# A change to a kernel

A Trainium2 kernel in raw Bass. Each change is traced through the code before it is run; then its result is given, and at the end why.

## The inputs

From the reference program:

~~~python
D_MODEL = 1024
BATCH = 1
SEQ = 1024
DEPTH = 2
RG_WIDTH = D_MODEL // 2
RG_BLOCKS = 8
RG_BLOCK = RG_WIDTH // RG_BLOCKS
CONV_WIDTH = 4
RG_C = 8.0
GLA_HEADS = 4
GLA_VDIM = D_MODEL // 2
GLA_KDIM = GLA_VDIM // 2
GLA_HK = GLA_KDIM // GLA_HEADS
GLA_HV = GLA_VDIM // GLA_HEADS
GLA_LOWRANK = 16
GLA_GATE_TAU = 16.0
GLA_CHUNK = 64
EVEN_IN = 2 * RG_WIDTH + 2 * GLA_KDIM + 2 * GLA_VDIM + GLA_LOWRANK
MIX_WIDTH = RG_WIDTH + GLA_VDIM
FOX_HEADS = 16
FOX_HD = D_MODEL // FOX_HEADS
FOX_BLOCK = 128
ODD_IN = 4 * D_MODEL + FOX_HEADS
D_FF = 4 * D_MODEL
N_EVEN = (DEPTH + 1) // 2
N_ODD = DEPTH // 2
ALPHA = (2 * DEPTH) ** 0.25
BETA = (8 * DEPTH) ** -0.25
LN_EPS = 1e-5
RMS_EPS = 1e-6
DEPTH_2 = 1
D_MIX = D_MODEL
D_A = D_MIX // 2
D_B = D_MIX - D_A
HEADS_A = 4
HEAD_DIM_A = D_A // HEADS_A
HEADS_B = 8
CHUNK = 128
CONV_B_WIDTH = 31
D_FF_2 = 2816
CONV_F_WIDTH = 3
D_IN = 2 * D_A + 2 * D_B
DEEPNORM_ALPHA = (2.0 * DEPTH_2) ** 0.25
_first_inputs = second_inputs
def setup_inputs(seed=0):
    out = dict(first_inputs(seed))
    for name, value in second_inputs(seed + 1).items():
        if name != "x":
            out[name + "_2"] = value
    return out
def setup_inputs(seed=0):
    import zlib
    import numpy as np
    out = dict(_drawn_inputs(seed))
    spreads = {}
    factors = {'ev_conv_b': 2.803,
     'ev_rg_ba': 44.453,
     'ev_rg_bx': 31.743,
     'ev_gla_w_up': 2.748,
     'ev_gla_b_up': 8.0,
     'ev_gla_norm_g': 6.141,
     'od_b_f': 32.28,
     'od_q_norm_g': 8.0,
     'od_k_norm_g': 8.0,
     'mlp_b1': 3.722,
     'mlp_b2': 2.675,
     'ln1_g_2': 2.69}
    for name, (base, spread) in spreads.items():
        noise = np.random.default_rng([zlib.crc32(name.encode()), seed]).standard_normal(out[name].shape)
        drawn = base * np.exp(spread * noise) if base else spread * noise
        out[name] = __import__('jax').numpy.asarray(drawn.astype(out[name].dtype))
    for name, factor in factors.items():
        out[name] = (out[name] * factor).astype(out[name].dtype)
    return out
~~~

## The kernel

This version passes the check below. Parts that the changes do not touch are left out, as marked.

~~~python
from contextlib import ExitStack, contextmanager
import numpy as np
import concourse.bass as bass
from concourse import mybir
F32 = mybir.dt.float32
F32R = mybir.dt.float32r
ALU = mybir.AluOpType
ACT = mybir.ActivationFunctionType
P = 128
D = 1024
SEQ = 1024
HALF = 512
# ... lines 13 to 27 left out
class Tally:
# ... lines 29 to 36 left out
    def wait_at(self, k):
# ... lines 38 to 41 left out
        elif self.per == 0:
# ... lines 43 to 84 left out
class Plan:
# ... lines 86 to 89 left out
        self.after = {}
        self.raw_last = {}
    def add(self, name, count, tiles, items, lead=0):
# ... lines 93 to 96 left out
        if items == 0:
            ph["first"] = []
            for j, (_, last, slot, _) in enumerate(tiles):
                before = last_by_slot.get(slot)
                if before is not None:
                    ph["first"].append(before)
                elif slot == 0:
                    ph["first"].append(("w_ready", self.tiles))
                else:
                    ph["first"].append(("gemm_done", self.slot_need.get(slot, 0)))
# ... lines 107 to 109 left out
            self.order.append(ph)
# ... lines 111 to 120 left out
        for j, (_, last, slot, _) in enumerate(tiles):
            before = self.slot_need.get(slot, 0) - self.items + lead
            if slot in last_by_slot:
                free.append(last_by_slot[slot] + 1)
                first.append(last_by_slot[slot] + 1)
            else:
                own = [t[1] for t in tiles if t[2] == slot][-1]
                free.append(own + 1 - items)
                first.append(before)
            last_by_slot[slot] = last
        for j in range(T):
            r = j % NRAW
            before = self.raw_last.get(r, -1) + 1 - self.tiles
            if j >= NRAW:
                raws.append(j - NRAW + 1)
            else:
                own = max(q for q in range(T) if q % NRAW == r)
                raws.append(max(before, own + 1 - T) if count > 1 else before)
        ph["free"], ph["first"], ph["raws"] = free, first, raws
        for slot, last in last_by_slot.items():
            self.slot_need[slot] = self.items + (count - 1) * items + last + 1
        self.items += count * items
        for j in range(T):
            self.raw_last[j % NRAW] = self.tiles + (count - 1) * T + j
        self.tiles += count * T
        self.phases[name] = ph
        self.order.append(ph)
    def claim(self, slots):
        for s in slots:
            self.slot_need[s + 1] = self.items
NSLOT, NRAW = 9, 2
RES_DVE = {1: 4, 2: 4, 3: 4, 4: 0, 5: 2}
RESID_STEPS = (1, 3, 5, 7)
FL_SLOT = 9
def res_dve(n):
    return sum(RES_DVE[i] for i in range(1, n + 1))
def res_pool(n):
    return NT + NT * n - res_dve(n)
def transposition_order():
    norm = lambda n: ([("u", n, 0, k) for k in range(NK)] + [("x", n, i) for i in range(4)] +
                      [("u", n, 1, k) for k in range(NK)])
    gate = lambda g: [("g", g, i) for i in range(2)]
    out = [("u", 0, h, k) for h in range(2) for k in range(NK)] + gate(0) + gate(1)
    out += norm(1) + norm(2) + gate(2) + gate(3) + norm(3) + norm(4)
    out += [("w", 0), ("s", 0)] + [(s, h, i) for h in range(2) for s in "cd" for i in range(4)] + norm(5)
    return out + [("x", 6, i) for i in range(4)]
BY_BLOCK = [[(4 * h + t, m) for t in range(4) for m in range(2)] for h in range(2)]
BY_COLUMN = [[(4 * h + t, m) for m in range(2) for t in range(4)] for h in range(2)]
ORDER0 = [0, 2, 1, 3]
AT0 = {u: i for i, u in enumerate([0, 1, 4, 5, 8, 9, 10, 11, 2, 3, 6, 7, 12, 13, 14, 15])}
# ... lines 171 to 178 stand in the diff
T_AT = {key: i for i, key in enumerate(transposition_order())}
T_BANK, T_BEFORE = [], []
for _i, _key in enumerate(transposition_order()):
    _low = _key[:2] in (("x", 2), ("g", 2)) or _key[:3] == ("u", 2, 1)
    if _key[:2] in (("c", 1), ("d", 1)):
        T_BANK.append(((0, 1, 4, 5) if _key[0] == "c" else (6, 7, 0, 1))[_key[2]])
    else:
        T_BANK.append((2 if _low else 5 if _key[:2] == ("g", 3) else 6) + _i % 2)
    T_BEFORE.append(([k for k, j in T_AT.items() if j < _i and T_BANK[j] == T_BANK[_i]] or [None])[-1])
def build(nc, A, out):
    ctx = ExitStack()
    with ctx:
        base = 16512
        end = nc.sbuf_usable_end
        def at(name, shape, offset, dt=F32):
            size = int(np.prod(shape[1:])) * 4
            assert offset + size <= end, (name, offset + size, end)
            return nc.alloc_sbuf_tensor_at(name, shape, dt, offset=offset)
        KB = 1024
        X = at("X", [P, NT, D], base)
        UH = at("UH", [P, NK, SEQ], base + 32 * KB, F32R)
        UL = at("UL", [P, NK, SEQ], base + 64 * KB, F32R)
        o = base + 96 * KB
        PV_W = 768
        names = {}
        def small(name, shape, dt=F32):
            nonlocal o
            t = at(name, shape, o, dt)
            names[name] = o
            o += (int(np.prod(shape[1:])) * 4 + 31) // 32 * 32
            return t
        PV = small("PV", [P, PV_W])
        VEC = small("VEC", [P, 29 * NK])
        MOD = small("MOD", [P, 4, 24])
        IDENT = small("IDENT", [P, P])
        ONES = small("ONES", [P, P])
        BLK = small("BLK", [P, P])
        MASKC = small("MASKC", [P, P])
        CS = small("CS", [P, NK])
        EPSL = small("EPSL", [P, 1])
        EPSR = small("EPSR", [P, 1])
        QKG = small("QKG", [P, 2])
# ... lines 221 to 232 left out
        WH.append(at("WHF", [P, P], scr[3] + 64 * KB, F32R))
        WL.append(at("WLF", [P, P], scr[3] + 64 * KB + 512, F32R))
        WR.append(at("WRF", [P, P], scr[3] + 64 * KB + 512))
        PS = nc.alloc_psum_tensor("PS", [P, 8 * HALF], F32)
        bank = lambda i, w=HALF: PS[:, i * HALF:i * HALF + w]
        sems = {}
        def S(name):
            if name not in sems:
                sems[name] = ctx.enter_context(nc.semaphore(name))
            return sems[name]
# ... lines 243 to 271 left out
        def tile_t(w, k0, starts):
            w_ = 256 // len(starts)
            return lambda it, r: [(view3(r, 4)[:, :, i * w_:(i + 1) * w_],
                                   w.rearrange("(k p) m -> p k m", p=P)[:, k0:k0 + 4, bass.ds(s(it), w_)])
                                  for i, s in enumerate(starts)]
        ev_in, ev_out = A["ev_w_in"][0], A["ev_w_out"][0]
        od_in, od_out = A["od_w_in"][0], A["od_w_out"][0]
        def plan_even():
# ... lines 280 to 283 left out
            plan.add("rg_first", 1, [(xr(0), 2, 0), (yr(0), 3, 1)], 8)
            plan.add("rg", 3, [(xr(1), 2, 0), (yr(1), 3, 1), (wo(0), 19, 2, row)], 24)
            plan.add("rg_last", 1, [(wo(3), 15, 0, row)], 16)
            q0, k0, v0, g0, z0 = 2 * RG, 2 * RG + 256, 2 * RG + 512, 2 * RG + 1024, 2 * RG + 1536
            slot = 0
            for p in range(2):
                I = 0
                tiles = []
                def t(src, last, gate=None):
                    nonlocal slot
                    tiles.append((src, last, slot % 3, gate))
# ... lines 295 to 311 left out
                plan.add(f"gla{p}", 1, tiles, I + 20)
        def plan_mlp(l):
            w1, w2 = A["mlp_w1"][l], A["mlp_w2"][l]
            tiles = []
            for i in range(4):
                tiles.append((tile_m(w1, lambda it, i=i: it * 512 + i * P), 12 + i, i))
            for t in range(2):
                gate = lambda r, t=t: (view3(r, 2), GROW[:, t * 512:(t + 1) * 512].unsqueeze(1).broadcast_to([P, 2, 512]))
                for q in range(2):
                    tiles.append((lambda it, r, q=q, t=t: [(view3(r, 2), rows2(w2, it * 4 + q * 2, 2, t * 512, 512))],
                                  16 + 4 * t + 3, 4 + 2 * t + q, gate))
            plan.add(f"mlp{l}", D_FF // 512, tiles, 24)
        odd_tiles, odd_at = [], {}
        def plan_odd():
            vg = lambda p: [lambda it, p=p: p * P + 2 * D, lambda it, p=p: p * P + 3 * D]
            def tile(name, p, src, last, gate=None):
                odd_at[name, p] = len(odd_tiles)
                slot = FL_SLOT if name == "fl" else (len(odd_tiles) + 1) % 4
                odd_tiles.append((src, last, slot, gate))
# ... lines 331 to 350 left out
            plan.add("odd", 1, odd_tiles, 0)
        def plan_spatial():
            w_in, w_out = A["w_in_2"], A["w_out_2"]
            tiles = []
            def tile(src, last):
                tiles.append((src, SP_AT[last], len(tiles) % 4))
            def rows(k0, mh, last):
                for k in (k0, k0 + 2):
                    tile(lambda it, r, k=k: [(view3(r, 2), rows2(w_out, k, 2, mh * 512, 512))], last)
# ... lines 360 to 369 left out
            for mh in range(2):
                rows(4, mh, ("y", 0, mh, 3))
            for mh in range(2):
                rows(0, mh, ("x", 1, mh, 3))
            for mh in range(2):
                rows(4, mh, ("y", 1, mh, 3))
            plan.add("sp", 1, tiles, len(SP_ITEMS))
        def plan_ffn():
# ... lines 378 to 382 left out
            plan.add("ffn", D_FF2 // 256, tiles, 24, lead=8)
# ... lines 384 to 471 left out
        VR, NMR = (at(n, [P, 16], s0 + 64640 + 64 * i) for i, n in enumerate(("VR", "NMR")))
        LBR, LBN = (at(n, [P, 4], s0 + 64768 + 32 * i) for i, n in enumerate(("LBR", "LBN")))
        BSX = [at(f"BSX{i}", [P, P], a) for i, a in enumerate((names["BLK"], names["MASKA"], names["IDENTR"], s0 + 64832))]
# ... lines 475 to 483 left out
        def _(pe):
# ... lines 485 to 500 left out
            def three(out, parts, signal=None):
                for i, (wh, wl, xh, xl) in enumerate(parts):
# ... lines 503 to 540 left out
            def out_item(b, tb, mh, parts, signal=None):
                o = PS[:, b * HALF:(b + 1) * HALF]
                x = slice((tb % 4) * P, (tb % 4 + 1) * P)
                for i, (wh, wl, xh, xl) in enumerate(parts):
# ... lines 545 to 548 left out
            def out_rows(rows, halves=(0, 1)):
                for h in halves:
                    for tb, mh in BY_BLOCK[h]:
                        c = slice(mh * HALF, (mh + 1) * HALF)
                        out_item(d_bank(), tb, mh, [(t[0][:, c], t[1][:, c], xh[:, half(h)], xl[:, half(h)])
                                                    for t, xh, xl in rows])
            def t_bank(key):
# ... lines 556 to 559 left out
                elif before is not None:
                    pe.wait_ge(S("t_free"), T_AT[before] + 1)
                return bank(T_BANK[i])
# ... lines 563 to 584 left out
            def ada_columns(sums, col):
                ada_sum.take()
                for i, s in enumerate(sums):
# ... lines 588 to 601 left out
            def mlp(l):
# ... lines 603 to 609 left out
                def down(quad, h, first, take=0):
                    banks = [d_bank() for _ in quad]
                    for q in range(2):
# ... lines 613 to 616 left out
                        for b, (tb, mh) in zip(banks, quad):
                            x = slice((tb % 4) * P, (tb % 4 + 1) * P)
                            t = tiles[4 + 2 * mh + q]
# ... lines 620 to 678 left out
            def even():
# ... lines 680 to 682 left out
                def xr_yr(ph, fresh=None):
                    t = []
                    for h in range(2):
                        for m in range(2):
                            if h == 0:
                                t.append(w_tile(ph, m))
# ... lines 689 to 799 left out
            def odd(fresh):
# ... lines 801 to 857 left out
                def fill(p, n, part):
                    if p > 7:
                        return
                    if n < 8 and n != 8:
                        if part == 0:
                            qk_piece(p, 2 * (n // 2), lo if n % 2 == 0 else hi)
                        elif n in (2, 4, 6):
                            sum_piece(p, n - 1)
                    elif n == 8:
# ... lines 867 to 889 left out
                def turn_probs(n):
# ... lines 891 to 894 left out
                    for s in range(tb + 1):
# ... lines 896 to 901 left out
                        elif s == tb:
# ... lines 903 to 922 left out
                def out_unit(p, i, banks=(7,)):
                    h = i // 8
                    tb, mh = BY_BLOCK[h][i % 8]
                    t = odd_tile("o", p)
                    c = slice(mh * HALF, (mh + 1) * HALF)
                    pe.wait_ge(S("od_ml"), 2 * p + h + 1)
                    pe.wait_ge(S("od_b7f"), 18 * p + 9 * h + max(1, i % 8 + 2 - len(banks)))
                    out_item(banks[i % len(banks)], tb, mh, [(t[0][:, c], t[1][:, c], MOH, MOL)], S("od_b7"))
# ... lines 931 to 969 left out
                        fill(p + 1, n, 1)
                        values(N)
                        if unit is not None:
                            out_unit(p - 1, unit + 1)
                odd_tile("o", 7)
                t_gate(3)
                turn_out(7, 0)
                pe.wait_ge(S("t_free"), T_AT["g", 3, 1] + 1)
                for i in range(8):
                    out_unit(7, i, (7, 4, 5, 6))
                turn_out(7, 1)
                for i in range(8, 16):
                    out_unit(7, i, (7, 4, 5, 6))
                pe.wait_ge(S("od_b7f"), 144)
                w_ready.skip(len(odd_tiles))
                t_u(3, 0, *range(NK))
            def spatial(fresh):
                ph, turn_w, turn_d = PH["sp"], [0], [0]
                def tile():
                    turn_w[0] += 1
                    return w_tile(ph, turn_w[0] - 1)
                def sp_d_bank():
                    d_free.take()
                    d_free.wait_at(2)
                    turn_d[0] += 1
                    return NA + (turn_d[0] - 1) % 2
                def t_conv(h, *ts):
                    if h:
                        a_free.wait_at(NA)
                    pe.wait_ge(S("sp_cx"), 4 * (h + 1))
                    for t in ts:
                        b = t_bank(("c", h, t))
                        for c in range(4):
                            mm = pe.transpose(b[:, c * P:(c + 1) * P], CX[:, c, t * P:(t + 1) * P], IDENT[:, :])
                        mm.then_inc(S("t_done"), 1)
                def t_back(h, *cs):
                    pe.wait_ge(S("lb_n"), h + 1)
                    for c in cs:
                        b = t_bank(("d", h, c))
                        for t in range(4):
                            mm = pe.transpose(b[:, t * P:(t + 1) * P], YT[:, t, c * P:(c + 1) * P], IDENT[:, :])
                        mm.then_inc(S("t_done"), 1)
                def mix(h):
                    pe.wait_ge(S("va_n"), h + 1)
                    for c in range(4):
                        b = sp_d_bank()
                        for t in range(4):
                            mm = pe.matmul(PS[:, b * HALF + t * P:b * HALF + (t + 1) * P],
                                           VS[:, 4 * h + t, c * P:(c + 1) * P], WST[:, c, :],
                                           start=(t == 0), stop=(t == 3), skip_group_check=True)
                        mm.then_inc(done, 1)
                def row_item(x, h, t, w, mh):
                    o = bank(sp_d_bank())
                    k = slice((4 * h + t) * P, (4 * h + t + 1) * P)
                    for c in range(4):
                        wh, wl = (i[:, (c % 2) * HALF:(c % 2 + 1) * HALF] for i in w[c // 2])
                        pe.matmul(o, x[:, c, k], wh, start=(c == 0), stop=False)
                        pe.matmul(o, x[:, 4 + c, k], wh, start=False, stop=False)
                        mm = pe.matmul(o, x[:, c, k], wl, start=False, stop=(c == 3))
                    mm.then_inc(done, 1)
                def t_mix():
                    pe.wait_ge(S("sp_in"), 16)
                    b = t_bank(("w", 0))
                    for hh in range(4):
                        mm = pe.transpose(b[:, hh * P:(hh + 1) * P], WSR[:, hh, :], IDENT[:, :])
                    mm.then_inc(S("t_done"), 1)
                def t_sums():
                    pe.wait_ge(S("wst_ready"), 1)
                    b = t_bank(("s", 0))
                    pe.matmul(b, ONES[:, :], WST[:, :, :].rearrange("p a b -> p (a b)"), start=True, stop=True)\
                        .then_inc(S("t_done"), 1)
                ag = {}
                d_free.wait_at(ND)
                for c0 in (0, 2):
                    for h in range(2):
                        for c in (c0, c0 + 1):
                            for m in range(2):
                                if h == 0:
                                    ag[m, c] = tile()
                                u_item(ag[m, c], h, fresh=fresh if c == m == 0 else None, b=sp_d_bank() if m else None)
                                i = 2 * c + m
                                if h == 0 and i == 0:
                                    t_rows(4, 0, 1)
                                elif h == 0 and i == 1:
                                    t_rows(4, 2, 3)
                                    t_u(4, 1, 0, 1)
                                elif h == 0 and i == 2:
                                    t_u(4, 1, 2, 3)
                                elif h == 0 and i == 3:
                                    t_u(4, 1, 4, 5, 6, 7)
                                    t_mix()
                        if (c0, h) == (0, 1):
                            t_sums()
                for c in range(4):
                    u_item(tile(), 0)
                pe.wait_ge(S("brow_in"), 16)
                v = []
                for p in range(2):
                    v.append((tile(), tile()))
                    for t in range(4):
                        token_item(*v[p], t, extra=BROW[0:1, 256 * p:256 * p + 256])
                for p in range(2):
                    for t in range(4, 8):
# ... lines 1073 to 1080 stand in the diff
                        t_back(0, 2 * c, 2 * c + 1)
                mix(1)
                pe.wait_ge(S("ys_ready"), 4)
                for mh in range(2):
# ... lines 1085 to 1090 stand in the diff
                    if h:
                        pe.wait_ge(S("sm_ready"), 8)
                    for mh in range(2):
                        if h == 0:
# ... lines 1095 to 1102 stand in the diff
                    for t in range(4):
                        row_item(UL, 1, t, w, mh)
                        i = 4 * mh + t
                        if 3 <= i < 7:
                            t_u(5, 0, 2 * i - 6, 2 * i - 5)
            def ffn(fresh):
                ph = PH["ffn"]
                slots = [(WH[t[2]], WL[t[2]]) for t in ph["tiles"]]
                def up(h, m, fresh=None):
                    if h == 0:
                        w_ready.take()
                    u_item(slots[m], h, fresh=fresh)
                def down_half(h, order):
                    h_ready.take(2)
                    if order == BY_BLOCK[h] and h == 0:
                        w_ready.take(2)
                    for i, (tb, mh) in enumerate(order):
                        if h == 0 and i % 4 == 0 and order == BY_COLUMN[0]:
                            w_ready.take()
                        t = slots[4 + mh]
                        out_item(d_bank(), tb, mh, [(t[0][:, k * HALF:(k + 1) * HALF], t[1][:, k * HALF:(k + 1) * HALF],
                                                     FH[:, k, half(h)], FL[:, k, half(h)]) for k in range(2)])
                up(0, 0, fresh)
                t_rows(5, 0, 1)
                up(0, 1)
                t_rows(5, 2, 3)
                t_u(5, 1, 0, 1)
                up(0, 2)
                t_u(5, 1, 2, 3)
                up(0, 3)
                t_u(5, 1, 4, 5, 6, 7)
                d_free.wait_at(ND)
                with rounds(pe, ph["count"] - 1, (w_ready, 6), (a_free, 8), (d_free, 16), (h_ready, 4)) as it:
                    for m in range(4):
# ... lines 1137 to 1154 left out
        def _(act):
# ... lines 1156 to 1179 left out
            def t_take(key):
                act.wait_ge(S("t_done"), T_AT[key] + 1)
                return bank(T_BANK[T_AT[key]])
# ... lines 1183 to 1208 left out
            for i, n in enumerate(("od_q_norm_g", "od_k_norm_g")):
# ... lines 1210 to 1387 left out
            def odd():
# ... lines 1389 to 1402 left out
                def evict(p, u):
# ... lines 1404 to 1412 left out
                    elif u % 2 == 0:
# ... lines 1414 to 1492 left out
                for p in range(8):
                    for n in range(16):
# ... lines 1495 to 1502 left out
                        elif n >= 9:
# ... lines 1504 to 1507 left out
                        elif n == 8:
# ... lines 1509 to 1529 left out
            def spatial():
# ... lines 1531 to 1544 left out
                def v_gelu(p, *ts):
                    for t in ts:
                        b = sp_bank(("v", p, t))
                        free(act.activation(VS[:, t, 256 * p:256 * p + 256], b[:, 0:256], ACT.Gelu))
                def v_std(h):
                    act.wait_ge(S("va_var"), h + 1)
                    act.activation(VR[:, :], MV[:, :, 1], ACT.Sqrt, bias=EPSL[:, :]).then_inc(S("va_std"), 1)
# ... lines 1552 to 1557 left out
                def conv_out(c0, h):
                    act.wait_ge(S("sp_tap"), CONV_B * (c0 + 4 * h + 2))
                    for c in (c0, c0 + 1):
                        act.activation(CX[:, c, :], bank(4 + c), ACT.Copy).then_inc(S("sp_cx"), 1)
# ... lines 1562 to 1582 left out
                        g, bb = pv("ln_b_g_2", c), pv("ln_b_b_2", c)
                        act.activation(UL[:, c, half(h)], b, ACT.Silu, bias=bb, scale=g)
                        act.activation(VS[:, c, :], b, ACT.Silu, bias=bb, scale=g)\
                            .then_inc(S("t_free"), 1)
                def round_mix(h):
                    for c in range(4):
                        act.wait_ge(S("sp_ty"), 4 * h + c + 1)
                        act.activation(UH[:, c, half(h)], UU[:, c, :], ACT.Copy).then_inc(S("smh"), 1)
                gates(0, 0)
                t_rows(4, 0, 1, 2, 3)
                t_u(4, 1, 0, 1)
                gates(1, 0)
                t_u(4, 1, 2, 3, 4, 5, 6, 7)
                act.activation(WST[:, :, :], t_take(("w", 0)).rearrange("p (h t) -> p h t", h=4), ACT.Copy)\
                    .then_inc(S("t_free"), 1)
                gates(0, 1)
                gates(1, 1)
                act.activation(TY[:, :, :], t_take(("s", 0)).rearrange("p (h t) -> p h t", h=4), ACT.Copy)\
                    .then_inc(S("t_free"), 1)
                gates(2, 0)
                gates(3, 0)
                gates(2, 1)
                gates(3, 1)
                u_gelu(0, 0)
                u_gelu(1, 0)
                conv_out(0, 0)
                u_gelu(2, 0)
                u_gelu(3, 0)
                act.wait_ge(S("x_ready"), res_pool(4))
                v_gelu(0, 0, 1, 2, 3)
                v_gelu(1, 0, 1)
                conv_out(2, 0)
                v_gelu(1, 2, 3)
                v_gelu(0, 4)
# ... lines 1617 to 1637 stand in the diff
                round_mix(1)
                conv_out(0, 1)
                conv_out(2, 1)
                conv_std(1)
                conv_apply(1)
                silus(1, 0, 1, 2, 3)
                gd.skip(len(SP_ITEMS))
                block_stds(0)
                t_u(5, 0, *range(NK))
            def ffn():
                fc = Tally(act, S("conv_ready"))
                fp = Tally(act, S("prod_ready"))
                block_stds(1)
                def evict(g, h, between={}):
                    for m in range(4):
                        b = a_bank()
                        if m == 0:
                            h_done.take(2)
                        ch = lambda n, r: PV[:, bass.ds(g * 2 + (pcol[n] + 44 * r + (m if m < 2 else 20 + m)), 1)]
                        act.activation(FZ[:, m, 2:2 + HALF], b, ACT.Copy)
                        free(act.activation(FY[:, m, :], b, ACT.Identity, bias=ch("conv_f_b_2", 0),
                                            scale=ch("conv_f_w_2", 2)))
                        for f, *args in between.get(m, []):
                            f(*args)
                    for m in range(2):
                        fc.take()
                        act.activation(FY[:, m, :], FY[:, m, :], ACT.Silu).then_inc(S("silu"), 1)
                    fc.skip(2)
                    for m in range(2):
                        fp.take()
                        act.activation(FH[:, m, half(h)], FY[:, m, :], ACT.Copy).then_inc(S("fh"), 1)
                evict(0, 0, {0: [(t_rows, 5, 0, 1)], 1: [(t_rows, 5, 2, 3), (t_u, 5, 1, 0, 1)], 2: [(t_u, 5, 1, 2, 3)],
                             3: [(t_u, 5, 1, 4, 5, 6, 7)]})
                with rounds(act, D_FF2 // 256 - 1, (gd, 24), (mine, 8), (h_done, 4), (fc, 8), (fp, 4)) as it:
                    evict(it, 1)
                    gd.skip(8)
                    evict(it + 1, 0)
                    gd.skip(8)
                evict(D_FF2 // 256 - 1, 1)
# ... lines 1677 to 1689 left out
        def _(dve):
# ... lines 1691 to 1705 left out
            def ada_add(out, w, k, signal=None):
# ... lines 1707 to 1709 left out
                else:
                    ins = dve.scalar_tensor_tensor(out=out, in0=w, scalar=c, in1=out, op0=ALU.mult, op1=ALU.add)
# ... lines 1712 to 1715 left out
            def add_x(order, between=None):
                for i, (tb, mh) in enumerate(order):
                    b = d_bank()
                    x = X[:, tb, half(mh)]
                    free(dve.tensor_tensor(x, b, x, ALU.add))
# ... lines 1721 to 1740 left out
            def ul(n, h, *ks):
                for k in ks:
                    dve.wait_ge(S("t_free"), T_AT["u", n, h, k] + 1)
                    dve.tensor_tensor(UL[:, k, half(h)], bank(T_BANK[T_AT["u", n, h, k]]),
                                      UH[:, k, half(h)].bitcast(F32), ALU.subtract).then_inc(S(f"u_ready{h}"), 1)
            def resid(n, *tbs):
                dve.wait_ge(S("t_free"), T_AT["x", n, 3] + 1)
                for t in tbs:
# ... lines 1749 to 1751 left out
                    dve.tensor_tensor(x, x, XB[n][:, :], ALU.add).then_inc(S("x_res"), 1)
# ... lines 1753 to 1762 left out
            def ln_vectors(n, mod, alpha, bias=None, gate=None):
# ... lines 1764 to 1766 left out
                if mod is not None:
                    tt(ug, g, MOD[:, mod, 8:16], ALU.mult)
                    tt(ub, b, MOD[:, mod, 8:16], ALU.mult)
                    tt(ub, ub, MOD[:, mod, 0:8], ALU.add)
                ts(xg, g, alpha, None, ALU.mult)
                ts(xb, b, alpha, None, ALU.mult)
                if bias is not None:
# ... lines 1774 to 1776 left out
                    tt(xb, xb, bias, ALU.add)
            def modulation(l, src, a=0, b=24):
                ad = pv("ada_b", 24 * l + a, b - a)
                tt(MOD[:, l, a:b], src, ad, ALU.add)
                lo = max(a, 8)
                ts(MOD[:, l, lo:b], MOD[:, l, lo:b], 1.0, None, ALU.add)
# ... lines 1783 to 1793 left out
            ts(u, le, 1.0, None, ALU.add)
# ... lines 1795 to 1798 left out
            tt(ll, ll, c, ALU.add)
# ... lines 1800 to 1816 left out
            def even():
                rga = Tally(dve, S("rg_a"))
                cch = Chain(dve, S("conv_chain"))
                def conv_and_gates(c):
                    pc = lambda n, j=0: PV[:, bass.ds(c + (pcol[n] + j), 1)]
                    for h in range(2):
                        af.take()
                        xc = XC[:, half(h)]
                        cch.done(dve.tensor_scalar(xc, XR[:, 3 + h * HALF:3 + h * HALF + HALF],
                                                   pc("ev_conv_w", 12), pc("ev_conv_b"), ALU.mult, ALU.add))
                        for k in range(2, -1, -1):
                            ins = dve.scalar_tensor_tensor(out=xc, in0=XR[:, k + h * HALF:k + h * HALF + HALF],
                                                           scalar=pc("ev_conv_w", 4 * k), in1=xc,
                                                           op0=ALU.mult, op1=ALU.add)
# ... lines 1831 to 1835 left out
                def lru():
                    rga.take()
                    cch.done(dve.tensor_tensor(HS[:, :], AA[:, :], AA[:, :], ALU.mult))
                    dve.scalar_tensor_tensor(out=TH[:, :], in0=HS[:, :], scalar=1.0, in1=TH[:, :],
                                             op0=ALU.add, op1=ALU.mult).then_inc(S("lru"), 1)
# ... lines 1841 to 1844 left out
                    cch.done(dve.tensor_tensor_scan(HS[:, :], AA[:, :], GI[:, :], 0.0, ALU.mult, ALU.add))
# ... lines 1846 to 1880 left out
                for p in range(2):
# ... lines 1882 to 1889 left out
                    for h in range(2):
                        chain.done(dve.tensor_tensor_scan(B[1][:, half(h)], CHM[:, :], B[0][:, half(h)], 0.0,
                                                          ALU.mult, ALU.add))
# ... lines 1893 to 1909 left out
                    for q in range(4):
                        banks = (d_bank(), d_bank())
                        for i in range(4):
# ... lines 1913 to 1917 left out
                            for hh in range(2):
                                r = slice(64 * hh, 64 * hh + 64)
                                ins = dve.scalar_tensor_tensor(
                                    out=STT_[r, n + 1, :], in0=STT_[r, n, :], scalar=DEC[r, n:n + 1],
                                    in1=banks[i % 2][r, (i // 2) * 256 + hh * P:(i // 2) * 256 + (hh + 1) * P],
                                    op0=ALU.mult, op1=ALU.add)
# ... lines 1924 to 2027 left out
            def odd():
# ... lines 2029 to 2041 left out
                def remainder(p, e):
# ... lines 2043 to 2045 left out
                    for i, (tl, t, th) in enumerate(((QL, QT, QH), (KL, KT, KH))):
# ... lines 2047 to 2049 left out
                def scores(N):
# ... lines 2051 to 2059 left out
                    dve.tensor_tensor_reduce(out=PR[N % 2][:, 0:w], in0=PS[:, 0:w],
                                             in1=NF[hh][:, 0:w], scale=1.0, scalar=-3.0e38, op0=ALU.add,
# ... lines 2062 to 2088 left out
                def out_unit(p, i, banks=(7,)):
                    h = i // 8
                    tb, mh = BY_BLOCK[h][i % 8]
# ... lines 2092 to 2094 left out
                    x = X[:, tb, half(mh)]
                    dve.tensor_tensor(x, bank(banks[i % len(banks)]), x, ALU.add).then_inc(S("od_b7f"), 1)
# ... lines 2097 to 2146 left out
            def spatial():
# ... lines 2148 to 2152 left out
                def product(c, h):
                    af.wait_at(SP_A["b", c, h] + 1)
                    y = YB[c][:, CONV_PAD + h * HALF:CONV_PAD + (h + 1) * HALF]
                    free(dve.scalar_tensor_tensor(out=y, in0=sp_bank(("a", c, h)), scalar=pv("b_in_2", 8 + c), in1=y,
                                                  op0=ALU.add, op1=ALU.mult))
                def conv(c0, h, between):
                    mine.wait_at(0)
                    for i in range(2 * CONV_B):
                        for f, *args in between.get(i, []):
                            f(*args)
                        if i >= 2:
                            dve.wait_ge(S("sp_tap"), taps[0] - 1)
                        elif h:
                            dve.wait_ge(S("sp_cx"), c0 + i + 1)
                        elif c0 and i == 0:
                            dve.wait_ge(S("t_free"), T_AT["s", 0] + 1)
                            dve.wait_ge(S("u_ready1"), NK * 5)
                        c, k = c0 + i % 2, CONV_PAD - i // 2
                        x = YB[c][:, k + h * HALF:k + (h + 1) * HALF]
                        w, y = pv("conv_b_w_2", 4 * k + c), bank(4 + c)
                        if i < 2:
                            ins = dve.tensor_scalar(y, x, w, pv("conv_b_b_2", c), ALU.mult, ALU.add)
                        else:
                            ins = dve.scalar_tensor_tensor(out=y, in0=x, scalar=w, in1=y, op0=ALU.mult, op1=ALU.add)
                        ins.then_inc(S("sp_tap"), 1)
                        taps[0] += 1
                def mask():
# ... lines 2180 to 2182 left out
                def mix_bias():
# ... lines 2184 to 2186 left out
                    for c in range(4):
                        ins = dve.scalar_tensor_tensor(out=BSX[c][:, :], in0=TY[:, c, :], scalar=vec("ab", 4)[:, c:c + 1],
                                                       in1=BSX[c][:, :], op0=ALU.mult, op1=ALU.add)
                    chain.done(ins)
                def v_stats(h, p):
# ... lines 2192 to 2206 left out
                def v_inverse(h):
                    inverse(VR[:, :], NMR[:, :], MV[:, :, 0], "va", h)
                def conv_inverse(h):
                    inverse(LBR[:, :], LBN[:, :], MVB[:, :, 0], "lb", h)
                def conv_stats(h):
                    for t in range(4):
# ... lines 2213 to 2217 left out
                        ins = dve.bn_stats(BSTB[:, t, :], bank(T_BANK[T_AT[key]]) if h else YT[:, t, :])
                    chain.done(ins)
                    for t in range(4):
                        ins = dve.bn_aggr(MVB[:, t, :], BSTB[:, t, :])
                    ins.then_inc(S("lb_var"), 1)
                def mixed(h, *cs):
                    for c in cs:
                        b = sp_bank(("m", c, h))
                        af.wait_at(SP_A["u", c, h] + 1)
                        if 4 * h + c:
                            dve.wait_ge(S("sp_ty"), 4 * h + c)
                        free(dve.scalar_tensor_tensor(out=TY[:, :, :], in0=b.rearrange("p (c t) -> p c t", c=4),
                                                      scalar=vec("ag", 4)[:, c:c + 1],
                                                      in1=BSX[c][:, :].unsqueeze(1).broadcast_to([P, 4, P]),
                                                      op0=ALU.mult, op1=ALU.add))
                        mine.wait_at(0)
                        dve.tensor_tensor(UU[:, c, :], UU[:, c, :], TY[:, :, :].rearrange("p a b -> p (a b)"), ALU.mult)\
                            .then_inc(S("sp_ty"), 1)
                def mix_low(h):
                    for c in range(4):
                        dve.wait_ge(S("smh"), 4 * h + c + 1)
                        dve.tensor_tensor(UH[:, 4 + c, half(h)], UU[:, c, :], UH[:, c, half(h)].bitcast(F32),
                                          ALU.subtract).then_inc(S("sm_ready"), 1)
                def silu_low(h, *cs):
                    for c in cs:
                        dve.wait_ge(S("t_free"), T_AT["d", h, c] + 1)
                        dve.tensor_tensor(UL[:, 4 + c, half(h)], VS[:, c, :], UL[:, c, half(h)].bitcast(F32),
                                          ALU.subtract).then_inc(S("ys_ready"), 1)
                def add(s, h, i):
                    mh, t = i // 4, i % 4
                    x = X[:, 4 * h + t, half(mh)]
                    free(dve.tensor_tensor(x, sp_bank((s, h, mh, t)), x, ALU.add))
                xhat(1)
                for c in range(4):
                    ins = dve.memset(YB[c][:, 0:CONV_PAD], 0.0)
                chain.done(ins)
                product(0, 0)
# ... lines 2255 to 2276 stand in the diff
                    if 4 <= i:
                        ul(5, 0, 2 * i - 8, 2 * i - 7)
                gd.skip(len(SP_ITEMS))
                af.skip(len(SP_A))
                stats(4, 5, 6, 7)
            def ffn():
                for m in range(4):
                    ins = dve.memset(FZ[:, m, 0:2], 0.0)
                chain.done(ins)
                silu, fh = Tally(dve, S("silu")), Tally(dve, S("fh"))
                fch = Chain(dve, S("ffn_chain"))
                conv = Tally(dve, S("conv_ready"))
                def gate_half(g, h, between={}):
                    gd.skip(4)
                    for m in range(4):
                        af.take()
                        w = lambda r: PV[:, bass.ds(g * 2 + (pcol["conv_f_w_2"] + 44 * r + (m if m < 2 else 20 + m)), 1)]
                        y = FY[:, m, :]
                        fch.done(dve.scalar_tensor_tensor(out=y, in0=FZ[:, m, 1:1 + HALF], scalar=w(1), in1=y,
                                                          op0=ALU.mult, op1=ALU.add))
                        dve.scalar_tensor_tensor(out=y, in0=FZ[:, m, 0:HALF], scalar=w(0), in1=y,
                                                 op0=ALU.mult, op1=ALU.add).then_inc(S("conv_ready"), 1)
                        conv.take()
                        if h == 0:
                            fch.done(dve.tensor_copy(FZ[:, m, 0:2], FZ[:, m, HALF:HALF + 2]))
                        else:
                            fch.done(dve.memset(FZ[:, m, 0:2], 0.0))
                        ul(5, 1, *between.get(m, []))
                def gate_tail(h, i):
                    m = i % 2
                    if i < 2:
                        silu.take()
                        dve.tensor_tensor(FY[:, m, :], FY[:, m, :], FY[:, 2 + m, :], ALU.mult)\
                            .then_inc(S("prod_ready"), 1)
# ... lines 2311 to 2314 left out
                def final(t):
# ... lines 2316 to 2320 left out
                    dve.scalar_tensor_tensor(out=x, in0=x, scalar=RS[:, t:t + 1], in1=XB[6][:, :],
                                             op0=ALU.mult, op1=ALU.add).then_inc(S("y_ready"), 1)
# ... lines 2323 to 2328 left out
                with rounds(dve, D_FF2 // 256 - 1, (gd, 24), (conv, 8), (mine, 16), (af, 8), (silu, 4), (fh, 4),
# ... lines 2330 to 2353 left out
        def _(sp):
# ... lines 2355 to 2369 left out
            for ph in plan.order:
# ... lines 2371 to 2380 left out
                def load(it):
                    for j, (src, _, _, _) in enumerate(ph["tiles"]):
# ... lines 2383 to 2386 left out
                        elif v > 0:
# ... lines 2388 to 2402 left out
        def _(pool):
# ... lines 2404 to 2421 left out
            def resid(n, first=None, count=NT):
                pool.wait_ge(S("t_free"), T_AT["x", n, 3] + 1)
                first = RES_DVE[n] if first is None else first
                for t in range(first, min(first + count, NT)):
# ... lines 2426 to 2429 left out
                    pool.tensor_tensor(x, x, XB[n][:, :], ALU.add).then_inc(S("x_ready"), 1)
# ... lines 2431 to 2434 left out
            for ph in plan.order:
                T = len(ph["tiles"])
                def split(it):
                    for j, (src, _, slot, gate) in enumerate(ph["tiles"]):
# ... lines 2439 to 2442 left out
                        if ph["items"]:
# ... lines 2444 to 2452 left out
                            elif v > 0:
# ... lines 2454 to 2474 left out
                if ph["count"] > 1:
                    per = [16 * sum(len(t[0](0, RAW[0])) for j, t in enumerate(ph["tiles"]) if j % NRAW == i)
# ... lines 2477 to 2479 left out
                    if n_gated:
                        pairs.append((gated, n_gated))
# ... lines 2482 to 2506 left out
~~~

## The check

Each version is built for the chip and then run in the instruction-level simulator with its race detector on. The run must end, and the outputs must be finite and agree with the reference within bounds. A version can fail by a data race, a semaphore race, a deadlock, NaN or inf, wrong values, a read of memory that it has not written, or a refusal by the build. The simulator fills memory that was never written with NaN and refuses most reads of bytes that still belong to an earlier tile.

## Change 1, to the kernel above

~~~diff
--- before.py
+++ after.py
@@ -171,8 +171,7 @@
 BANK0 = [5, 5, 6, 6, 5, 6, 5, 6, 5, 5, 6, 6, 5, 6, 5, 6]
 SP_ITEMS = ([(m, c, h) for c0 in (0, 2) for h in range(2) for c in (c0, c0 + 1) for m in "ba"] +
             [("u", c, 0) for c in range(4)] + [("v", p, t) for p in range(2) for t in range(4)] +
-            [("v", 0, t) for t in range(4, 8)] + [("v", 1, 4), ("v", 1, 5)] + [("m", c, 0) for c in range(4)] +
-            [("v", 1, t) for t in range(6, 8)] + [("u", c, 1) for c in range(4)] + [("m", c, 1) for c in range(4)] +
+            [("v", p, t) for p in range(2) for t in range(4, 8)] + [("m", c, 0) for c in range(4)] + [("u", c, 1) for c in range(4)] + [("m", c, 1) for c in range(4)] +
             [(s, h, mh, t) for s, h in (("y", 0), ("x", 0), ("x", 1), ("y", 1)) for mh in range(2) for t in range(4)])
 SP_AT = {key: i for i, key in enumerate(SP_ITEMS)}
 SP_A = {key: i for i, key in enumerate([k for k in SP_ITEMS if k[0] in "buv"])}
@@ -1073,8 +1072,7 @@
                         token_item(*v[p], t, extra=BROW[0:1, 256 * p:256 * p + 256])
                         if p == 0 and t < 6:
                             t_conv(0, 2 * t - 8, 2 * t - 7)
-                        if (p, t) == (1, 5):
-                            mix(0)
+                mix(0)
                 for c in range(4):
                     u_item(tile(), 1)
                     if c < 2:
@@ -1085,6 +1083,7 @@
                     w = tile(), tile()
                     for t in range(4):
                         row_item(UL, 0, t, w, mh)
+                t_conv(1, 0, 1, 2, 3)
                 pe.wait_ge(S("sm_ready"), 4)
                 w = []
                 for h in range(2):
@@ -1095,8 +1094,8 @@
                             w.append((tile(), tile()))
                         for t in range(4):
                             row_item(UH, h, t, w[mh], mh)
-                t_conv(1, 0, 1, 2, 3)
-                t_back(1, 0, 1, 2, 3)
+                        if (h, mh) == (1, 0):
+                            t_back(1, 0, 1, 2, 3)
                 pe.wait_ge(S("ys_ready"), 8)
                 for mh in range(2):
                     w = tile(), tile()
@@ -1617,21 +1616,21 @@
                 conv_rows(0, 1)
                 v_gelu(0, 5)
                 conv_rows(2, 3)
+                v_gelu(0, 6)
                 v_std(0)
-                v_gelu(0, 6, 7)
+                v_gelu(0, 7)
                 v_apply(0)
                 v_gelu(1, 4)
                 conv_std(0)
                 v_gelu(1, 5)
                 conv_apply(0)
-                v_gelu(1, 6)
+                v_gelu(1, 6, 7)
                 round_mix(0)
-                v_gelu(1, 7)
                 u_gelu(0, 1)
                 silus(0, 0, 1)
-                v_std(1)
                 u_gelu(1, 1)
                 silus(0, 2, 3)
+                v_std(1)
                 v_apply(1)
                 u_gelu(2, 1)
                 u_gelu(3, 1)
@@ -2255,22 +2254,32 @@
                 ul(4, 1, 0, 1, 2, 3)
                 product(1, 0)
                 ul(4, 1, 4, 5, 6, 7)
-                conv(0, 0, {4: [(mask,)], 12: [(product, 0, 1)], 26: [(product, 1, 1)], 40: [(product, 2, 0)],
-                            54: [(product, 3, 0)], 58: [(mix_bias,)]})
-                conv(2, 0, {6: [(product, 2, 1)], 20: [(product, 3, 1)]})
-                conv(0, 1, {2: [(v_stats, 0, 0)], 14: [(v_stats, 0, 1)], 20: [(v_inverse, 0)], 24: [(conv_stats, 0)],
-                            28: [(conv_inverse, 0)], 34: [(mixed, 0, 0, 1, 2, 3)], 38: [(mix_low, 0)],
-                            44: [(v_stats, 1, 0), (v_stats, 1, 1)], 48: [(v_inverse, 1)], 52: [(silu_low, 0, 0, 1)],
-                            58: [(silu_low, 0, 2, 3)]})
+                conv(0, 0, {4: [(mask,)], 17: [(product, 0, 1)], 34: [(product, 1, 1)], 51: [(product, 2, 0)],
+                            56: [(mix_bias,)]})
+                product(3, 0)
+                conv(2, 0, {10: [(product, 2, 1)], 26: [(product, 3, 1)]})
+                conv(0, 1, {14: [(v_stats, 0, 0)], 34: [(v_stats, 0, 1)], 44: [(conv_stats, 0)], 48: [(v_inverse, 0)]})
                 x_ready(4, 0)
                 x_ready(4, 1)
-                adds = [("y", 0, i) for i in range(8)] + [("x", 0, i) for i in range(8)] + [("x", 1, i) for i in range(8)]
-                steps = {8 + 2 * i: [(add, *a)] for i, a in enumerate(adds)}
-                conv(2, 1, {0: [(mixed, 1, 0, 1, 2, 3)], 4: [(mix_low, 1)], **steps})
+                conv(2, 1, {2: [(conv_inverse, 0)], 14: [(mixed, 0, 0, 1, 2, 3)], 18: [(mix_low, 0)],
+                            26: [(v_stats, 1, 0), (v_stats, 1, 1)], 34: [(silu_low, 0, 0, 1)], 44: [(silu_low, 0, 2, 3)],
+                            48: [(v_inverse, 1)], 56: [(mixed, 1, 0, 1, 2, 3)], 60: [(mix_low, 1)]})
+                for i in range(8):
+                    add("y", 0, i)
                 conv_stats(1)
+                for i in range(4):
+                    add("x", 0, i)
+                conv_inverse(1)
+                for i in range(4, 8):
+                    add("x", 0, i)
                 stats(0, 1, 2, 3)
-                conv_inverse(1)
-                silu_low(1, 0, 1, 2, 3)
+                for i in range(4):
+                    add("x", 1, i)
+                silu_low(1, 0, 1)
+                add("x", 1, 4)
+                silu_low(1, 2, 3)
+                for i in range(5, 8):
+                    add("x", 1, i)
                 xhat(0)
                 for i in range(8):
                     add("y", 1, i)
~~~

### Trace

1. Hunks in order.
 a. `SP_ITEMS`: ("v",1,6) and ("v",1,7) move ahead of the four ("m",c,0). `SP_AT` and `SP_A` are rebuilt from it.
 b. PE `spatial`: `mix(0)` moves from after token item (1,5) to after (1,7). `t_conv(1, 0, 1, 2, 3)` moves ahead of the x rows, and `t_back(1, ...)` moves behind the x rows of (h, mh) = (1, 0).
 c. ACT: `v_gelu(0,6)` moves ahead of `v_std(0)`, `v_gelu(1,7)` ahead of `round_mix(0)`, and `v_std(1)` behind `silus(0, 2, 3)`.
 d. DVE: `conv_inverse(0)`, `mixed(0)`, `mix_low(0)`, `v_stats(1,·)`, `silu_low(0,·)` and `v_inverse(1)` leave `conv(0, 1, ...)` for `conv(2, 1, ...)`. The `mixed(1)`/`mix_low(1)` pair goes from its start to its end, and the adds move behind it. `product(3,0)` moves between the first two convs.
 Touched: PSUM banks of `conv`, transposes, a and d banks; semaphores `sp_tap`, `sp_cx`, `t_free`, `t_done`, `lb_n`, `va_n`, `smh`, `sm_ready`, `ys_ready`.

2. Hunk a against PE order. The token loop for `t in range(4, 8)` emits v(0,4..7), then v(1,4..7), then `mix(0)` emits m(0..3), then u(c,1), then `mix(1)`. The new list reads the same: eight v, four m, four u, four m. The total of items is unchanged. After that PE emits y0, x0, x1, y1, matching the tail. The transposes are not items. No mismatch.

3. Do PE and ACT block each other around v(1,6) and v(1,7)? From the printed code, `t_conv(1)` waits `a_free.wait_at(NA)` before using banks 0, 1, and `sp_d_bank` gives `NA + ... % 2`. With conv in 4 to 7 this points to two a banks and two d banks, though the definition of NA is left out. v(1,6) needs the bank of v(1,4), freed by `v_gelu(1, 4)` before `conv_std(0)`. v(1,7) needs v(1,5), freed by `v_gelu(1, 5)` before `conv_apply(0)`. `v_std(0)` still precedes `v_gelu(0, 7)`; it waits on `va_var`, given by DVE at tap 34 of `conv(0, 1)` over tokens 0 to 3 as the arguments suggest (the body is left out). No cycle appears there.

4. The first half chain, by who waits on whom. DVE `conv_stats(0)` at tap 44 of `conv(0,1)` raises `lb_var`. ACT `conv_std(0)` follows. DVE `conv_inverse(0)` now runs at tap 2 of `conv(2, 1)`. ACT `conv_apply(0)` needs that, then `v_gelu(1, 6, 7)`, then `round_mix(0)` waits `sp_ty` 1 to 4, raised by `mixed(0)` at tap 14. `mixed(0)` needs PE `mix(0)`, whose `va_n` 1 comes from `v_apply(0)`, earlier on ACT. So the handshake advances. It also shows that `lb_n` 1 cannot be reached until DVE is inside `conv(2, 1)`.

5. Which banks does `conv(2, 1)` use? `c, k = c0 + i % 2, CONV_PAD - i // 2` and `y = bank(4 + c)`: with c0 = 2, tap 0 has c = 2 and writes bank 6, tap 1 has c = 3 and writes bank 7. Taps 2 to 61 accumulate in place: `scalar_tensor_tensor(out=y, in0=x, scalar=w, in1=y, ...)`. A middle trip, i = 30, reads and writes bank 6; the last, i = 61, bank 7. These banks hold live sums from tap 0 until ACT's `conv_out(2, 1)` copies them into CX.

6. Who else writes banks 6 and 7 in that span? `T_BANK` takes the special banks only for `_key[:2] in (("c", 1), ("d", 1))`. For ("d", 0, c), `_low` is false (it is not x 2, g 2 or u 2 1) and it is not ("g", 3), so the bank is `6 + _i % 2`. The four consecutive keys ("d", 0, 0..3) therefore alternate over banks 6 and 7, two each. `t_back(0, 2 * c, 2 * c + 1)` on PE transposes YT into these, each of the four 128-column pieces of a bank, so the whole 512 columns are overwritten.

7. Does a wait hold them apart? `t_back` has `pe.wait_ge(S("lb_n"), h + 1)`; by step 4 this opens only after `conv_inverse(0)` at tap 2 of `conv(2, 1)`, hence after taps 0 and 1 have written banks 6 and 7. `t_bank` waits `t_free` of the previous transpose in the same bank, here a ("c", 0, ·) key, already freed by `conv_rows`. Nothing in it looks at `sp_tap`. On the DVE side `conv` at i >= 2 waits only `dve.wait_ge(S("sp_tap"), taps[0] - 1)`, its own chain, and at i = 0, 1 with h = 1 only `sp_cx` 3 and 4, which are first-half copies. The DVE waits on `t_free` of ("d", 0, ·) sit in `silu_low(0, 0, 1)` at tap 34 and `silu_low(0, 2, 3)` at tap 44, long after the first writes.

8. In the earlier order, did something close this? `silu_low(0, 0, 1)` and `silu_low(0, 2, 3)` stood at taps 52 and 58 of `conv(0, 1)`, whose accumulators are banks 4 and 5. Their wait `T_AT["d", h, c] + 1` on `t_free` made every d transpose of half 0 written and read by ACT before DVE entered `conv(2, 1)`. The move removes that order.

9. Could PE be forced after the last tap by another path? PE reaches `t_back(0, 0, 1)` after u(0,1), and `t_back(0, 2, 3)` after u(1,1). DVE at tap 34 must wait for the first pair of silus, and at tap 44 for the second. So the transposes cannot all come after tap 61: they are required to land between tap 2 and tap 44. On every schedule banks 6 and 7 are overwritten while the tap sums are live. PE writes and DVE taps 3 to 33 are also unordered. The Trainium skill's PSUM page states that a TensorE write and a VectorE access to one bank and quadrant at once raise a collision, and that hardware does not arbitrate. ACT's `silus(0, ·)` reads of banks 6 and 7 against DVE tap writes are likewise unordered.

10. Remaining places, for anything met earlier. `product(3, 0)` moves after `conv(0, 0, ...)` and before `conv(2, 0)`; the c = 3 taps start after it, and it writes YB[3] as before. `conv(0, 1)` uses banks 4 and 5, while t_conv(0) uses 6 and 7 after `sp_cx` 4, which follows `conv_out(2, 0)`; those ("c", 0) banks are read by `conv_rows` before `conv_std(0)`, and `conv_stats(0)` takes YT, so they stay clear of `conv(2, 1)`.

11. The second half. `t_conv(1)` waits `sp_cx` 8, raised after `conv_out(2, 1)`; PE has issued only y0 rows by then, and DVE frees their banks with eight adds before `conv_stats(1)`. After the x(1, mh 0) rows `t_back(1)` waits `lb_n` 2, which needs `conv_inverse(1)`, placed after four x0 adds; PE can issue that far. `silu_low(1, 0, 1)` follows four x1 adds, as t_back does. No cycle is found, so the run is not stopped before the conflict.

12. Weighing. The fault of steps 5 to 9 is certain on every schedule: PE transposes and DVE accumulation share banks 6 and 7 with no ordering between them. It would also spoil the half-1 convolution of channel blocks 2 and 3, but the race detector should meet the unordered accesses before any comparison of values. No hang stands in front of it. The forecast is a data race in PSUM, with wrong values the alternative if the detector did not report it.

Verdict before the run: it fails with a data race (chance of passing: 3 in 100).

### Result

The version failed with a data race.

~~~text
PsumBankConflict: PSUM bank conflict (core 0): PE WRITE(PS) and the earlier DVE WRITE(PS) both use PSUM bank 6, partitions 0-31, and nothing orders them: the earlier instruction is DVE instruction #2303 and engine PE is only synchronized with DVE instructions through #2297.
Prior Instruction I-21420 : DVE TensorScalarPtr wait:S[sp_tap]>=199 out=[dt.float32@PS_set+3072:[[4096, 128], [1, 512]]] in=[dt.float32@YB2_192_set+535:[[1054, 128], [1, 512]], dt.float32@PV_52_set+492:[[768, 128], [1, 1]], dt.float32@PS_set+3072:[[4096, 128], [1, 512]]] op0=AluOpType.mult reverse0=False op1=AluOpType.add reverse1=False apply_transpose=False is_tensor_scalar_addr=False is_scalar_tensor_tensor=True is_tensor_tensor_scan=False negate_second_output=False  update:S[sp_tap]++1
Current Instruction I-12907 :  PE Matmult wait:S[t_free]>=109 out=[dt.float32@PS_set+3072:[[4096, 128], [1, 128]]] in=[dt.float32@IDENT_55_set:[[128, 128], [1, 128]], dt.float32@YT_197_set:[[2048, 128], [1, 128]]] start_tensor_calc=True stop_tensor_calc=True is_transpose=True tile_size=(128, 128) tile_position=(0, 0) 
~~~

## Why change 1 failed

Another version passed the same check. Against the failing version:

~~~diff
--- before.py
+++ after.py
@@ -179,7 +179,9 @@
 T_BANK, T_BEFORE = [], []
 for _i, _key in enumerate(transposition_order()):
     _low = _key[:2] in (("x", 2), ("g", 2)) or _key[:3] == ("u", 2, 1)
-    if _key[:2] in (("c", 1), ("d", 1)):
+    if _key[:2] == ("d", 0):
+        T_BANK.append(4 + _key[2] % 2)
+    elif _key[:2] in (("c", 1), ("d", 1)):
         T_BANK.append(((0, 1, 4, 5) if _key[0] == "c" else (6, 7, 0, 1))[_key[2]])
     else:
         T_BANK.append((2 if _low else 5 if _key[:2] == ("g", 3) else 6) + _i % 2)
@@ -1003,6 +1005,7 @@
                         mm.then_inc(S("t_done"), 1)
                 def t_back(h, *cs):
                     pe.wait_ge(S("lb_n"), h + 1)
+                    pe.wait_ge(S("sp_cx"), 6 + 2 * h)
                     for c in cs:
                         b = t_bank(("d", h, c))
                         for t in range(4):
@@ -1624,6 +1627,7 @@
                 conv_std(0)
                 v_gelu(1, 5)
                 conv_apply(0)
+                conv_out(0, 1)
                 v_gelu(1, 6, 7)
                 round_mix(0)
                 u_gelu(0, 1)
@@ -1635,7 +1639,6 @@
                 u_gelu(2, 1)
                 u_gelu(3, 1)
                 round_mix(1)
-                conv_out(0, 1)
                 conv_out(2, 1)
                 conv_std(1)
                 conv_apply(1)
~~~

`conv(2, 1, ...)` keeps its running sums in banks 6 and 7 (`bank(4 + c)`, c = 2, 3). `T_BANK` also places the half-0 back-transposes there: ("d", 0, 0) has index 110, so 6 + 110 % 2 = 6, and its previous user, index 108, gives the reported `t_free` >= 109.

Three convs of 62 taps leave `taps[0]` at 186, so `sp_tap` >= 199 is tap 14, a bank 6 accumulation. Change 1 moves `conv_inverse(0)` to tap 2 of that conv and `silu_low(0, ...)` to taps 34 and 44. `t_back(0, ...)` must therefore run mid-conv, and neither its waits nor the taps' waits order the two. Before, `silu_low(0, ...)` at taps 52 and 58 of `conv(0, 1)` waited for all four transposes and their reads first.

The deciding rule, from the skill's PSUM page and the message: two engines must be ordered per bank and quadrant.

The repair cures it. The half-0 back-transposes go to banks 4 and 5, `sp_cx` >= 6 holds them until those banks are copied out, and `conv_out(0, 1)` moves ahead of the silus so that this wait can be met.

A chip would be harmed: the transposes overwrite live sums whatever the timing, and overlapping accesses raise a collision.

The trace in hindsight. Steps 5 to 9 decided it, with the right banks and the right lost order.

Step 9, "DVE taps 3 to 33 are also unordered", is false at its lower end: the message has PE synchronized through #2297. At least the eight compute instructions of `mixed(0)` lie between tap 13 and #2303 (`mix_low(0)` comes only at tap 18), so taps up to 13 are ordered and the race starts at tap 14.

Step 7, "here a ("c", 0, ·) key", holds only for ("d", 0, 0) and ("d", 0, 1); the other two wait on those d keys, `t_free` >= 111 and 112.

Steps 3 and 10 lean on left-out bodies. The result settles that no deadlock comes before the conflict; the passing version keeps step 11's second-half order and completes. Wrong values in the failing version: not run.

To carry over. When a handshake moves from one accumulation loop into the next, list the PSUM banks that its transposes use and compare them with the banks the new loop accumulates in; a wait that ordered the two may have moved along with it.
